# Block-product (Strassen-style) scheme extended from the MLP up projection to the down projection, with the residual folded into the combination terms

A Trainium2 kernel in Tile, reviewed for correctness before it was run.

## The reference

~~~python
import jax, jax.numpy as jnp
from jax import lax
import numpy as np
D_MODEL = 2048
BATCH = 1
SEQ = 256
DEPTH = 1
CHUNK = 64
HG_HEADS = 8
HG_DK = 128
HG_DV = 128
HG_WIDTH = HG_HEADS * HG_DV
AT_HEADS = 16
AT_DH = 64
AT_WIDTH = AT_HEADS * AT_DH
LEFT_CHUNKS = 8
BAND = (LEFT_CHUNKS + 1) * CHUNK
REL_CLIP = 256
N_REL = 2 * REL_CLIP + 1
D_FF = 4 * D_MODEL
N_BRANCH = 2
EPS = 1e-6
D_IN = 4 * HG_WIDTH + 3 * AT_WIDTH + N_BRANCH * D_MODEL
SPLIT_POINTS = (HG_WIDTH, 2 * HG_WIDTH, 3 * HG_WIDTH, 4 * HG_WIDTH,
                4 * HG_WIDTH + AT_WIDTH, 4 * HG_WIDTH + 2 * AT_WIDTH, 4 * HG_WIDTH + 3 * AT_WIDTH)
kernel_name = "hybrid_hgrn2_chunkattn_gated_block"
def rms_norm(x, w):
    xf = x.astype(jnp.float32)
    y = xf * lax.rsqrt(jnp.mean(xf * xf, axis=-1, keepdims=True) + EPS)
    return (y * w.astype(jnp.float32)).astype(x.dtype)
def hgrn2_scan(q, k, v, log_g):
    B, H, T, DK = q.shape
    DV = v.shape[-1]
    nc = T // CHUNK
    def to_chunks(a):
        return a.reshape(B, H, nc, CHUNK, a.shape[-1]).transpose(2, 0, 1, 3, 4)
    causal = jnp.tril(jnp.ones((CHUNK, CHUNK), dtype=bool))
    def step(S, inp):
        qc, kc, vc, gc = inp
        b = jnp.cumsum(gc, axis=2)
        o_inter = jnp.einsum('bhtk,bhkv->bhtv', qc * jnp.exp(b), S)
        diff = b[:, :, :, None, :] - b[:, :, None, :, :]
        decay = jnp.exp(jnp.where(causal[:, :, None], diff, -jnp.inf))
        scores = jnp.einsum('bhtk,bhtsk,bhsk->bhts', qc, decay, kc)
        o_intra = jnp.einsum('bhts,bhsv->bhtv', scores, vc)
        b_last = b[:, :, -1:, :]
        S_new = jnp.exp(b_last[:, :, 0, :])[..., None] * S + jnp.einsum(
            'bhsk,bhsv->bhkv', kc * jnp.exp(b_last - b), vc)
        return S_new, o_inter + o_intra
    S0 = jnp.zeros((B, H, DK, DV), jnp.float32)
    _, o = lax.scan(step, S0, (to_chunks(q), to_chunks(k), to_chunks(v), to_chunks(log_g)))
    return o.transpose(1, 2, 0, 3, 4).reshape(B, H, T, DV)
def chunk_band_attention(q, k, v, rel_bias):
    B, H, T, Dh = q.shape
    nc = T // CHUNK
    pad = LEFT_CHUNKS * CHUNK
    kp = jnp.pad(k, ((0, 0), (0, 0), (pad, 0), (0, 0)))
    vp = jnp.pad(v, ((0, 0), (0, 0), (pad, 0), (0, 0)))
    idx = (jnp.arange(nc) * CHUNK)[:, None] + jnp.arange(BAND)[None, :]
    kb = kp[:, :, idx, :]
    vb = vp[:, :, idx, :]
    qc = q.reshape(B, H, nc, CHUNK, Dh)
    valid = idx >= pad
    t = jnp.arange(CHUNK)
    j = jnp.arange(BAND)
    rel = t[:, None] + pad - j[None, :]
    rel_idx = jnp.clip(rel, -REL_CLIP, REL_CLIP) + REL_CLIP
    bias = rel_bias[:, rel_idx].astype(jnp.float32)
    s = jnp.einsum('bhnqd,bhnkd->bhnqk', qc, kb).astype(jnp.float32) * (Dh ** -0.5) + bias[:, None]
    s = jnp.where(valid[:, None, :], s, -jnp.inf)
    p = jax.nn.softmax(s, axis=-1).astype(v.dtype)
    o = jnp.einsum('bhnqk,bhnkd->bhnqd', p, vb)
    return o.reshape(B, H, T, Dh)
def mixer_block(u, w_in, lb, hg_norm_w, rel_bias, w_branch_a, w_branch_b, w_out):
    B, T, _ = u.shape
    z = u @ w_in
    hq, hf, hi, hg, aq, ak, av, gates = jnp.split(z, SPLIT_POINTS, axis=-1)
    def to_heads(a, h):
        return a.reshape(B, T, h, -1).transpose(0, 2, 1, 3)
    f = jax.nn.sigmoid(hf.astype(jnp.float32))
    g = lb + (1.0 - lb) * f
    log_g = jnp.log(g)
    kk = 1.0 - g
    q = jax.nn.silu(hq.astype(jnp.float32)) * (HG_DK ** -0.5)
    o = hgrn2_scan(to_heads(q, HG_HEADS), to_heads(kk, HG_HEADS),
                   to_heads(hi.astype(jnp.float32), HG_HEADS), to_heads(log_g, HG_HEADS))
    o = o.transpose(0, 2, 1, 3)
    o = rms_norm(o, hg_norm_w) * jax.nn.silu(hg.reshape(B, T, HG_HEADS, HG_DV).astype(jnp.float32))
    y_a = o.reshape(B, T, HG_WIDTH).astype(u.dtype)
    ya = chunk_band_attention(to_heads(aq, AT_HEADS), to_heads(ak, AT_HEADS),
                              to_heads(av, AT_HEADS), rel_bias)
    y_b = ya.transpose(0, 2, 1, 3).reshape(B, T, AT_WIDTH)
    gate_a, gate_b = jnp.split(jax.nn.sigmoid(gates), 2, axis=-1)
    merged = gate_a * (y_a @ w_branch_a) + gate_b * (y_b @ w_branch_b)
    return merged @ w_out
def setup_inputs(seed: int = 0) -> dict:
    key = jax.random.key(seed)
    ks = jax.random.split(key, 13)
    f32 = jnp.float32
    x = jax.random.normal(ks[0], (BATCH, SEQ, D_MODEL), f32)
    w_in = jax.random.normal(ks[1], (DEPTH, D_MODEL, D_IN), f32) * D_MODEL ** -0.5
    lb_logits = jax.random.normal(ks[2], (DEPTH + 1, HG_WIDTH), f32)
    hg_norm_w = 1.0 + 0.02 * jax.random.normal(ks[3], (DEPTH, HG_DV), f32)
    rel_bias = 0.1 * jax.random.normal(ks[4], (DEPTH, AT_HEADS, N_REL), f32)
    w_branch_a = jax.random.normal(ks[5], (DEPTH, HG_WIDTH, D_MODEL), f32) * HG_WIDTH ** -0.5
    w_branch_b = jax.random.normal(ks[6], (DEPTH, AT_WIDTH, D_MODEL), f32) * AT_WIDTH ** -0.5
    w_out = jax.random.normal(ks[7], (DEPTH, D_MODEL, D_MODEL), f32) * D_MODEL ** -0.5
    norm_mix_w = 1.0 + 0.02 * jax.random.normal(ks[8], (DEPTH, D_MODEL), f32)
    norm_mlp_w = 1.0 + 0.02 * jax.random.normal(ks[9], (DEPTH, D_MODEL), f32)
    w_up = jax.random.normal(ks[10], (DEPTH, D_MODEL, D_FF), f32) * D_MODEL ** -0.5
    w_down = jax.random.normal(ks[11], (DEPTH, D_FF, D_MODEL), f32) * D_FF ** -0.5
    norm_final_w = 1.0 + 0.02 * jax.random.normal(ks[12], (D_MODEL,), f32)
    return {"x": x, "w_in": w_in, "lb_logits": lb_logits, "hg_norm_w": hg_norm_w,
            "rel_bias": rel_bias, "w_branch_a": w_branch_a, "w_branch_b": w_branch_b,
            "w_out": w_out, "norm_mix_w": norm_mix_w, "norm_mlp_w": norm_mlp_w,
            "w_up": w_up, "w_down": w_down, "norm_final_w": norm_final_w}
def reference(x, w_in, lb_logits, hg_norm_w, rel_bias, w_branch_a, w_branch_b, w_out,
              norm_mix_w, norm_mlp_w, w_up, w_down, norm_final_w):
    lb_all = jnp.cumsum(jax.nn.softmax(lb_logits.astype(jnp.float32), axis=0), axis=0)
    h = x
    for l in range(DEPTH):
        h = h + mixer_block(rms_norm(h, norm_mix_w[l]), w_in[l], lb_all[l], hg_norm_w[l],
                            rel_bias[l], w_branch_a[l], w_branch_b[l], w_out[l])
        u = rms_norm(h, norm_mlp_w[l])
        h = h + jnp.square(jax.nn.relu(u @ w_up[l])) @ w_down[l]
    return rms_norm(h, norm_final_w)
_drawn_inputs = setup_inputs
def setup_inputs(seed=0):
    import zlib
    import numpy as np
    out = dict(_drawn_inputs(seed))
    spreads = {}
    factors = {'hg_norm_w': 21.624,
     'rel_bias': 44.645,
     'norm_mix_w': 5.431,
     'norm_mlp_w': 14.59,
     'norm_final_w': 24.835}
    for name, (base, spread) in spreads.items():
        noise = np.random.default_rng([zlib.crc32(name.encode()), seed]).standard_normal(out[name].shape)
        drawn = base * np.exp(spread * noise) if base else spread * noise
        out[name] = __import__('jax').numpy.asarray(drawn.astype(out[name].dtype))
    for name, factor in factors.items():
        out[name] = (out[name] * factor).astype(out[name].dtype)
    return out
~~~

## The kernel before

This version passed the check below.

Parts that the change does not touch are left out, as marked.

~~~python
from contextlib import ExitStack
import concourse.bass as bass
import concourse.tile as tile
from concourse import mybir
from concourse._compat import with_exitstack
from concourse.masks import make_identity
F32 = mybir.dt.float32
F32R = mybir.dt.float32r
I32 = mybir.dt.int32
AF = mybir.ActivationFunctionType
ALU = mybir.AluOpType
AX = mybir.AxisListType
PSUM = bass.MemoryType.PSUM
P = 128
T = 256
NM = T // P
D = 2048
KD = D // P
FF = 8192
NC = 512
CH = 64
EPS = 1e-6
HG = 1024
DK = 128
NH = 4
NEG = -1e30
LN_MIN = 2.0 ** -64
C_HQ, C_HF, C_AQ, C_AK, C_GA, C_GB = 0, HG, 2 * HG, 3 * HG, 4 * HG, 4 * HG + D
C_HI, C_HG, C_AV = 0, HG, 2 * HG
# ... lines 30 to 37 left out
def tile_hybrid_block(
    ctx: ExitStack,
    tc: tile.TileContext,
    x, x_t, cols, w_in_t, w_in_n, hg_norm_w, rel_bias, w_branch_a, w_branch_b,
    w_out, w_up, w_down, norm_final_w, out,
):
    nc = tc.nc
    x, out = x[0], out[0]
    rel_bias = rel_bias[0]
    const = ctx.enter_context(tc.tile_pool(name="const", bufs=1))
    apool = ctx.enter_context(tc.tile_pool(name="apool", bufs=8))
    small = ctx.enter_context(tc.tile_pool(name="small", bufs=4))
    wpool_cm = tc.tile_pool(name="wpool", bufs=1)
    wpool = wpool_cm.__enter__()
    ps_cms = [tc.tile_pool(name=n, bufs=2, space=PSUM) for n in ("ps_acc", "ps_tp", "ps_sm")]
    ps_acc, ps_tp, ps_sm = [cm.__enter__() for cm in ps_cms]
    vt = const.tile([P, 48], F32, name="vt")
    nc.scalar.dma_start(vt, cols)
    wmix, wmlp = vt[:, 0:16], vt[:, 16:32]
    ident = const.tile([P, P], F32, name="ident")
    make_identity(nc, ident)
    ones = const.tile([P, 1], F32, name="ones")
    nc.gpsimd.memset(ones, 1.0)
    warm = const.tile([P, P], F32, name="warm")
    ps_warm = ps_sm.tile([P, P], F32, name="ps_warm", tag="sm")
# ... lines 63 to 66 left out
    mhalf = const.tile([P, 32], F32, name="mhalf")
    nc.gpsimd.memset(mhalf[:, 0:4], -0.5)
    room = small.tile([P, 8], F32, name="room", tag="room", bufs=1)
    nc.gpsimd.memset(room, 0.0)
    def split(hi, lo, src, copy=None):
        (copy or nc.scalar.copy)(hi, src)
        nc.vector.tensor_tensor(lo, src, hi.bitcast(F32), op=ALU.subtract)
    def rsqrt(dst, ssq, n, width):
        ms = small.tile([P, width], F32, name="ms", tag=f"ms{width}")
        nc.vector.tensor_scalar(ms, ssq, 1.0 / n, EPS, op0=ALU.mult, op1=ALU.add)
        nc.gpsimd.tensor_tensor(dst, ms, mhalf[:, :width], op=ALU.pow)
    def new_act(what):
        return apool.tile([P, 4, 2, T], F32R, name=f"act_{what}", tag="act")
    def transpose4(src, what):
        tp = ps_tp.tile([P, 4, P], F32, name=f"tp_{what}", tag="tp")
# ... lines 82 to 84 left out
    def weights(w, n0, nkt, ncols, what, pieces=None, kt0=0, beside=0):
# ... lines 86 to 88 left out
        for k0 in range(0, nkt, kpr):
            raw = wpool.tile([P, 4 * NC], F32, name=f"raw_{what}_{k0}", tag="raw", bufs=3)
            narrow = w.shape[-1] < ncols
            if narrow:
                nb, k8 = ncols // T, (kt0 + k0) % 8
                nc.sync.dma_start(raw.rearrange("p (c a n) -> p c a n", c=nb, n=T),
                                  w[n0 // T:n0 // T + nb, (kt0 + k0) // 8, :, k8:k8 + kpr, :].rearrange("c p a n -> p c a n"))
                raw = raw.rearrange("p (c a n) -> p a c n", c=nb, n=T)
            else:
                raw = raw.rearrange("p (a n) -> p a n", n=ncols)
            def load(a, n):
                (nc.scalar if k0 + a < beside else nc.sync).dma_start(raw[:, a:a + n, :], w[n0 // ncols, (kt0 + k0) // kpr, :, a:a + n, :])
            if not pieces and not narrow:
                load(0, kpr)
            for i in range(0, kpr, half):
                wh = wpool.tile([P, 2 * NC], F32R, name=f"wh_{what}_{k0 + i}", tag="wh", bufs=4)
                wl = wpool.tile([P, 2 * NC], F32R, name=f"wl_{what}_{k0 + i}", tag="wl", bufs=4)
# ... lines 106 to 108 left out
                while a < half:
                    n = pieces.pop(0) if pieces else half
                    if n < half:
                        load(i + a, n)
                    with tc.high_priority(offset=2000):
                        dst = [w_[:, a:a + n].rearrange("p a (c n) -> p a c n", n=T) if narrow else w_[:, a:a + n]
                               for w_ in (wh, wl)]
                        split(*dst, raw[:, i + a:i + a + n], nc.vector.tensor_copy if n == 1 and not beside else None)
                    for j in range(a, a + n):
                        yield k0 + i + j, wh[:, j, :], wl[:, j, :]
                    a += n
    def new_acc(what):
        return ps_acc.tile([P, 2, NC], F32, name=f"acc_{what}", tag="acc")
    def gemm(lhs, w, n0, nkt, what, tail=0, kt0=0):
        acc = [new_acc(f"{what}_{m}")[:, 0, :] for m in range(NM)] if tail else new_acc(what)
        part = (lambda m: acc[m]) if tail else (lambda m: acc[:, m, :])
        def mm(m, kt, wh, wl):
            h = lhs[kt // 4][:, kt % 4, 0, m * P:(m + 1) * P]
            lo = lhs[kt // 4][:, kt % 4, 1, m * P:(m + 1) * P]
            nc.tensor.matmul(part(m), h, wh, start=kt == 0, stop=False)
            nc.tensor.matmul(part(m), h, wl, start=False, stop=False)
            nc.tensor.matmul(part(m), lo, wh, start=False, stop=kt == nkt - 1)
        held = []
        for kt, wh, wl in weights(w, n0, nkt, NC, what, kt0=kt0):
            if kt >= nkt - tail:
                held.append((kt, wh, wl))
                continue
            for m in range(NM):
                mm(m, kt, wh, wl)
# ... lines 138 to 140 left out
        return acc
    def gemm_t(rhs, w, n0, nkt, what):
        acc = new_acc(what)
        for a in weights(w, n0, nkt, T, what):
            mm_t(acc, rhs, nkt, *a)
        return acc
# ... lines 147 to 156 left out
    def add_parts(dst, acc):
        with tc.high_priority(offset=2000):
            nc.scalar.copy(dst, acc[:, :, T:])
            nc.vector.tensor_tensor(dst, acc[:, :, 0:T], dst, op=ALU.add)
    hpool_cm = tc.tile_pool(name="hpool", bufs=1, reuse_waits="tile")
    hp = hpool_cm.__enter__()
    def h2(what, bufs=10):
        return hp.tile([P, 2, T], F32, name=what, tag="h2", bufs=bufs)
    xT = [new_act(f"x{c}") for c in range(4)]
    accs = [new_acc("hf0"), new_acc("hq0")]
    ws = [weights(w_in_t, C_HF, KD, T, "hf0", (1, 1) + (2,) * 7),
          weights(w_in_t, C_HQ, KD, T, "hq0", (1, 1) + (2,) * 7, beside=4)]
    steps = [1, 1] + [2] * (KD // 2 - 1)
    starts = [sum(steps[:i]) for i in range(len(steps))]
    xsq = small.tile([P, NM], F32, name="xsq", tag="xsq", bufs=1)
    def squares(m):
        xr = apool.tile([P, D], F32, name=f"xr{m}", tag="act")
# ... lines 174 to 176 left out
    for kt, n in zip(starts, steps):
# ... lines 178 to 180 left out
        with tc.high_priority(offset=2000):
            for j in range(n):
                g, hi = wmix[:, kt + j:kt + j + 1], xT[c][:, a + j, 0, :]
                if kt < 2:
                    nc.vector.tensor_scalar(hi, xw[:, j, :], g, None, op0=ALU.mult)
                else:
                    nc.scalar.activation(hi, xw[:, j, :], AF.Copy, scale=g)
                nc.vector.scalar_tensor_tensor(xT[c][:, a + j, 1, :], xw[:, j, :], g, hi.bitcast(F32),
                                               op0=ALU.mult, op1=ALU.subtract)
        for i in range(2):
            while done[i] < kt + n:
                mm_t(accs[i], xT, KD, *next(ws[i]))
                done[i] += 1
    def rows(factors, what):
        wide = small.tile([P, NM, P], F32, name=f"wide_{what}", tag="wide", bufs=2)
        nc.vector.tensor_copy(wide, bc(factors, 2, P))
        tp = ps_tp.tile([P, NM, P], F32, name=f"tp_{what}", tag="tp")
        for m in range(NM):
            nc.tensor.transpose(tp[:, m, :], wide[:, m, :], ident)
        r = const.tile([P, T], F32, name=f"rows_{what}")
# ... lines 201 to 203 left out
    lb = const.tile([P, 8], F32, name="lb")
    omlb = const.tile([P, 8], F32, name="omlb")
    lm = const.tile([P, 8], F32, name="lm")
    e01 = const.tile([P, 2, 8], F32, name="e01")
    nc.vector.tensor_tensor(lm, l0, l1, op=ALU.max)
    nc.vector.tensor_tensor(e01[:, 0, :], l0, lm, op=ALU.subtract)
    nc.vector.tensor_tensor(e01[:, 1, :], l1, lm, op=ALU.subtract)
    nc.scalar.activation(e01, e01, AF.Exp)
    nc.vector.tensor_tensor(lm, e01[:, 0, :], e01[:, 1, :], op=ALU.add)
    nc.vector.reciprocal(lm, lm)
    nc.vector.tensor_tensor(lb, e01[:, 0, :], lm, op=ALU.mult)
    nc.vector.tensor_scalar(omlb, lb, -1.0, 1.0, op0=ALU.mult, op1=ALU.add)
    def band(v, pattern, top):
        nc.gpsimd.memset(v, 1.0)
# ... lines 218 to 221 left out
    LEVELS = (2, 8, 32)
    mask1 = const.tile([P, 64], F32, name="mask1")
    band(mask1, [[-2, 64]], 1)
    masks = const.tile([P, len(LEVELS), 192], F32, name="masks")
# ... lines 226 to 229 left out
    reset = const.tile([P, 2 * T], F32, name="reset")
    nc.gpsimd.memset(reset, 1.0)
    nc.gpsimd.memset(reset.rearrange("p (c t) -> p c t", t=CH)[:, :, 0:1], 0.0)
    hgw = const.tile([P, DK], F32, name="hgw")
    nc.gpsimd.dma_start(hgw, bass.AP(tensor=hg_norm_w.tensor, offset=hg_norm_w.offset, ap=[[0, P], [1, DK]]))
    c128 = const.tile([P, 2, 4], F32, name="c128")
# ... lines 236 to 238 left out
    add_parts(z0, accs[1])
    acc_f1 = gemm_t(xT, w_in_t, C_HF + T, KD, "hf1")
    for m in range(NM):
        squares(m)
    rstd = const.tile([P, NM], F32, name="rstd")
    rsqrt(rstd, xsq, D, NM)
    rstd_t = rows(rstd, "rstd")
    rstd8_t = const.tile([P, T], F32, name="rstd8_t")
    nc.vector.tensor_scalar(rstd8_t, rstd_t, 0.125, None, op0=ALU.mult)
    f1, z1 = h2("f1"), h2("zq1")
    add_parts(f1, acc_f1)
    add_parts(z1, gemm_t(xT, w_in_t, C_HQ + T, KD, "hq1"))
    def z_t(col, what, dst, factor, acc=None):
        add_parts(dst, acc or gemm_t(xT, w_in_t, col, KD, what))
        nc.vector.tensor_tensor(dst, dst, bc(factor, 1, 2), op=ALU.mult)
        return dst
    def hf_pair(u, f):
        nc.vector.tensor_tensor(f, f, bc(rstd_t, 1, 2), op=ALU.mult)
        nc.scalar.activation(f, f, AF.Sigmoid)
        for h in range(2):
            hh = 2 * u + h
            nc.vector.tensor_scalar(f[:, h, :], f[:, h, :], omlb[:, hh:hh + 1], lb[:, hh:hh + 1],
                                    op0=ALU.mult, op1=ALU.add)
        kk = h2(f"kk{u}")
        nc.vector.tensor_scalar(kk, f, -1.0, 1.0, op0=ALU.mult, op1=ALU.add)
        nc.vector.tensor_scalar(f, f, LN_MIN, None, op0=ALU.max)
        lg = h2(f"lg{u}")
        nc.scalar.activation(lg, f, AF.Ln)
        b = h2(f"b{u}")
        nc.vector.tensor_tensor_scan(b.rearrange("p h t -> p (h t)"), reset,
                                     lg.rearrange("p h t -> p (h t)"), 0.0, ALU.mult, ALU.add)
        return f, kk, b
    def hq_pair(u, z, g):
# ... lines 272 to 274 left out
        q = hp.tile([P, 2, NM, 192], F32, name=f"q{u}", tag="q", bufs=2)
        half = lambda a: a.rearrange("p h (m t) -> p h m t", t=P)
        nc.vector.scalar_tensor_tensor(q[:, :, :, 0:P], half(z), DK ** -0.5, half(s), op0=ALU.mult, op1=ALU.mult)
        odd = lambda a: a.rearrange("p h m (j u) -> p h m j u", u=2)[:, :, :, :, 1]
        for h in range(2):
            nc.vector.tensor_tensor(q[:, h, :, P:], odd(q[:, :, :, 0:P])[:, h], odd(half(g))[:, h], op=ALU.mult)
        return q
    def v_chunk(g):
        acc = gemm(xT, w_in_n, C_HI + g * NC, KD, f"hi{g}")
        vs = []
        for m in range(NM):
            v = hp.tile([P, NC], F32, name=f"v{g}{m}", tag="tok", bufs=5)
# ... lines 287 to 289 left out
    def hg_chunk(g):
        acc = gemm(xT, w_in_n, C_HG + g * NC, KD, f"hg{g}")
        gws = []
        for m in range(NM):
            s = hp.tile([P, NC], F32, name=f"gw{g}{m}", tag="tok", bufs=5)
# ... lines 295 to 300 left out
    def hgrn_scores(n, kk, b, q):
        sd = hp.tile([P, 2, NM, P], F32, name=f"sd{n}", tag="sd", bufs=2)
        for h in range(2):
            ps = ps_sm.tile([P, NM, 192], F32, name=f"ps{n}_1{h}", tag="sm")
# ... lines 305 to 309 left out
        for i, B in enumerate(LEVELS):
            npar = 2 * T // (4 * B)
            blocks = lambda a: a.rearrange("p h t -> p (h t)").rearrange("p (n v b) -> p n v b", v=4, b=B)
            bv = blocks(b)
            end = bv[:, :, :, B - 1]
            el = hp.tile([P, npar, 4, B], F32, name=f"el{n}_{B}", tag="e", bufs=2)
            nc.vector.tensor_tensor(el, bc(end, 3, B), bv, op=ALU.subtract)
            nc.scalar.activation(el, el, AF.Exp)
            kl = hp.tile([P, npar, 4, B], F32, name=f"kl{n}_{B}", tag="kl", bufs=3)
            nc.vector.tensor_tensor(kl, blocks(kk), el, op=ALU.mult)
            er = hp.tile([P, npar, 4, B], F32, name=f"er{n}_{B}", tag="e", bufs=2)
            rr = small.tile([P, npar, 4], F32, name=f"rr{n}_{B}", tag=f"rr{B}", bufs=2)
            if B < CH // 2:
                nc.vector.tensor_tensor(er[:, :, 1:4, :], bv[:, :, 1:4, :], bc(end[:, :, 0:3], 3, B), op=ALU.subtract)
                nc.scalar.activation(er[:, :, 1:4, :], er[:, :, 1:4, :], AF.Exp)
                nc.vector.tensor_tensor(rr[:, :, 1:3], end[:, :, 1:3], end[:, :, 0:2], op=ALU.subtract)
                nc.scalar.activation(rr[:, :, 1:3], rr[:, :, 1:3], AF.Exp)
            else:
                two = lambda a, j: a.rearrange("p n (w j) b -> p n w j b", j=2)[:, :, :, j, :]
                nc.vector.tensor_tensor(two(er, 1), two(bv, 1), bc(two(bv, 0)[:, :, :, B - 1], 3, B), op=ALU.subtract)
                nc.scalar.activation(two(er, 1), two(er, 1), AF.Exp)
                nc.scalar.activation(two(er, 0), two(bv, 0), AF.Exp)
                nc.vector.tensor_copy(rr, er[:, :, :, B - 1])
            qr = hp.tile([P, npar, 6, B], F32, name=f"qr{n}_{B}", tag="qr", bufs=2)
            wide = lambda a, k: a.rearrange("p (a n) k b -> p a n (k b)", n=32 // B)[:, :, :, k]
            qv = q[:, :, :, 0:P].rearrange("p h m t -> p (h m) t").rearrange("p a (n w) -> p a n w", w=4 * B)
            nc.vector.tensor_tensor(wide(qr, slice(0, 3 * B)), qv[:, :, :, B:], wide(er, slice(B, 4 * B)), op=ALU.mult)
# ... lines 337 to 340 left out
            for h in range(2):
                ps = ps_sm.tile([P, NM, 192], F32, name=f"ps{n}_{B}{h}", tag="sm")
# ... lines 343 to 349 left out
                for d0, k0, k1 in ((1, 0, 3), (2, 3, 5), (3, 5, 6)):
                    k = slice(k0 * B, k1 * B)
                    nc.vector.copy_predicated(dst[:, :, :, d0 * B:], bc(mask[:, :, k], 1, NM), src[:, :, :, k])
        heads = lambda a: a.rearrange("p (h m) v b -> p h m v b", m=NM)
        r = rr.rearrange("p (h m) v -> p h m v", m=NM)
        r0, r1 = r[:, :, 0, :], r[:, :, 1, :]
        d128 = small.tile([P, 2, 4], F32, name=f"d128{n}", tag="d128", bufs=2)
# ... lines 357 to 362 left out
        kc = hp.tile([P, 2, 4, 32], F32, name=f"kc{n}", tag="kc", bufs=1)
        nc.vector.tensor_tensor(kc, heads(kl)[:, :, 0], bc(c128, 3, 32), op=ALU.mult)
        ql = hp.tile([P, 2, 4, 32], F32, name=f"ql{n}", tag="ql", bufs=1)
        nc.vector.tensor_tensor(ql[:, :, 0, :], q[:, :, 1, 0:32], heads(er)[:, :, 1, 0, :], op=ALU.mult)
        nc.vector.tensor_tensor(ql[:, :, 1:4, :], heads(qr)[:, :, 1, 0:3, :], bc(d128[:, :, 1:4], 3, 32), op=ALU.mult)
        ps = ps_sm.tile([P, 2, P], F32, name=f"ps{n}_128", tag="sm")
# ... lines 369 to 371 left out
        so = hp.tile([P, 2, P], F32, name=f"so{n}", tag="so", bufs=2)
# ... lines 373 to 375 left out
    def hgrn_out(g, h0, sc, vs, gws):
# ... lines 377 to 380 left out
        for m in range(NM):
            po = ps_sm.tile([P, 2, DK], F32, name=f"po{n}{m}", tag="sm")
# ... lines 383 to 387 left out
            o = hp.tile([P, 2, DK], F32, name=f"o{n}{m}", tag="o", bufs=4)
            sq = hp.tile([P, 2, DK], F32, name=f"osq{n}{m}", tag="osq", bufs=1)
            s2 = small.tile([P, 2], F32, name=f"os{n}{m}", tag="os")
            nc.scalar.activation(sq, po, AF.Square)
            nc.vector.tensor_reduce(s2, sq, axis=AX.X, op=ALU.add)
            ro = small.tile([P, 2], F32, name=f"ro{n}{m}", tag="ro")
            rsqrt(ro, s2, DK, 2)
# ... lines 395 to 399 left out
        def finish():
            for m in range(NM):
                tp = ps_tp.tile([P, 2, P], F32, name=f"tpo{n}{m}", tag="tp")
# ... lines 403 to 406 left out
    def fq(u):
        if u == 0:
            f, z = f0, z0
        elif u == 1:
            f, z = f1, z1
        else:
            f, z = h2(f"f{u}"), h2(f"zq{u}")
            add_parts(f, gemm_t(xT, w_in_t, C_HF + u * T, KD, f"hf{u}"))
            add_parts(z, gemm_t(xT, w_in_t, C_HQ + u * T, KD, f"hq{u}"))
        g, kk, b = hf_pair(u, f)
        return kk, b, hq_pair(u, z, g)
    out0 = out1 = None
    for g in range(2):
        ya.append(new_act(f"ya{g}"))
# ... lines 421 to 427 left out
        gws = hg_chunk(g)
        s1 = hgrn_scores(u + 1, *a1)
        out0 = hgrn_out(g, 0, s0, vs, gws)
        def out1(g=g, s1=s1, vs=vs, gws=gws, out0=out0):
            finish = hgrn_out(g, 2, s1, vs, gws)
            out0()
            finish()
    acc_q0 = gemm_t(xT, w_in_t, C_AQ, KD, "aq00")
    out1()
    hpool_cm.__exit__(None, None, None)
    bpool_cm = tc.tile_pool(name="bpool", bufs=1, reuse_waits="tile")
    bp = bpool_cm.__enter__()
    yb = []
    def qk_chunk(col, what, factor, acc=None):
        return z_t(col, what, bp.tile([P, 2, T], F32, name=f"{what}T", tag="qk", bufs=6), factor, acc)
    def attn_head(g, j, pr, qT, kT):
        hd = g * 8 + 2 * pr + j
        r = slice(64 * j, 64 * j + 64)
        bias = bp.tile([P, T], F32, name=f"bias{hd}", tag="bias", bufs=3)
# ... lines 447 to 449 left out
        ps = ps_sm.tile([P, 3 * P], F32, name=f"s{hd}", tag="sm")
        nc.tensor.matmul(ps[:, 0:P], qT[r, 0:P], kT[r, 0:P], start=True, stop=True)
        nc.tensor.matmul(ps[:, P:], qT[r, P:T], kT[r, :], start=True, stop=True)
        s = bp.tile([P, 3 * P], F32, name=f"sb{hd}", tag="s", bufs=2)
        nc.vector.tensor_tensor(s[:, 0:P], ps[:, 0:P], rev(bias[:, 0:P]), op=ALU.add)
        nc.vector.tensor_tensor(s[:, P:], ps[:, P:], rev(bias), op=ALU.add)
        mx = small.tile([P, 2], F32, name=f"mx{hd}", tag="mx")
        nc.vector.tensor_reduce(mx[:, 0:1], s[:, 0:P], axis=AX.X, op=ALU.max, negate=True)
        nc.vector.tensor_reduce(mx[:, 1:2], s[:, P:], axis=AX.X, op=ALU.max, negate=True)
        sums = small.tile([P, 2], F32, name=f"sum{hd}", tag="sums")
        nc.scalar.activation(s[:, 0:P], s[:, 0:P], AF.Exp, bias=mx[:, 0:1], accum_out=sums[:, 0:1])
        nc.scalar.activation(s[:, P:], s[:, P:], AF.Exp, bias=mx[:, 1:2], accum_out=sums[:, 1:2])
        rs = small.tile([P, 2], F32, name=f"rs{hd}", tag="rs")
        nc.vector.reciprocal(rs, sums)
        tp = ps_tp.tile([P, 3, P], F32, name=f"tpp{hd}", tag="tp")
        for i in range(3):
            nc.tensor.transpose(tp[:, i, :], s[:, i * P:(i + 1) * P], ident)
        pt = bp.tile([P, 3, P], F32, name=f"pt{hd}", tag="pt", bufs=4)
        nc.scalar.copy(pt, tp)
        return pt, rs
    def attn_values(g, pr, hds, vs):
        hi, lo = yb[g][:, :, 0, :], yb[g][:, :, 1, :]
        po = ps_sm.tile([P, NM, 2, 64], F32, name=f"pa{g}{pr}", tag="sm")
# ... lines 473 to 477 left out
        o = bp.tile([P, NM, 2, 64], F32, name=f"oa{g}{pr}", tag="oa", bufs=2)
        for j, (pt, rs) in enumerate(hds):
            for m in range(NM):
                nc.vector.tensor_scalar(o[:, m, j, :], po[:, m, j, :], rs[:, m:m + 1], None, op0=ALU.mult)
        def finish():
            tp = ps_tp.tile([P, NM, P], F32, name=f"tpa{g}{pr}", tag="tp")
# ... lines 484 to 487 left out
    def gate_chunk(col, what):
        acc = gemm(xT, w_in_t, col, KD, what)
        gate = []
        for m in range(NM):
            s = bp.tile([P, NC], F32, name=f"gate_{what}{m}", tag="gate", bufs=16)
# ... lines 493 to 495 left out
    for g in range(2):
        qT = [qk_chunk(C_AQ + g * NC + i * T, f"aq{g}{i}", rstd8_t, None if g or i else acc_q0) for i in range(2)]
        kT = [qk_chunk(C_AK + g * NC + i * T, f"ak{g}{i}", rstd_t) for i in range(2)]
        acc = gemm(xT, w_in_n, C_AV + g * NC, KD, f"av{g}")
        vs = []
        for m in range(NM):
            v = bp.tile([P, NC], F32, name=f"av{g}{m}", tag="av", bufs=4)
            nc.scalar.activation(v, acc[:, m, :], AF.Copy, scale=rstd[:, m:m + 1])
            vs.append(v)
        yb.append(new_act(f"yb{g}"))
        hds, fin = None, None
        for pr in range(5):
            last, lastfin = hds, fin
            if pr < 4:
                hds = [attn_head(g, j, pr, qT[pr // 2][:, pr % 2, :], kT[pr // 2][:, pr % 2, :]) for j in range(2)]
            if last:
                fin = attn_values(g, pr - 1, last, vs)
            if lastfin:
                lastfin()
# ... lines 515 to 524 left out
    for n in range(4):
        for y, w, gate, what in ((ya, w_branch_a, ga[n], "ba"), (yb, w_branch_b, gb[n], "bb")):
            acc = gemm(y, w, n * NC, 8, f"{what}{n}")
            for m in range(NM):
                nc.vector.tensor_tensor(gate[m], acc[:, m, :], gate[m], op=ALU.mult)
            if what == "ba" and n:
                turn(n - 1)
        for m in range(NM):
            nc.vector.tensor_tensor(ga[n][m], ga[n][m], gb[n][m], op=ALU.add)
    turn(3)
    bpool_cm.__exit__(None, None, None)
    wpool_cm.__exit__(None, None, None)
    for cm in ps_cms[::-1]:
        cm.__exit__(None, None, None)
    mp = ctx.enter_context(tc.tile_pool(name="mpool", bufs=1, reuse_waits="tile"))
    RT, WB, TB = 8, 6, 9
    sp = ctx.enter_context(tc.tile_pool(name="spool", bufs=1, reuse_waits="tile"))
    ps_k = ctx.enter_context(tc.tile_pool(name="ps_k", bufs=7, space=PSUM, reuse_waits="tile"))
    ps_tp = ctx.enter_context(tc.tile_pool(name="ps_tp2", bufs=1, space=PSUM, reuse_waits="tile"))
    def piece(w, n0, kt, q, what):
        raw = sp.tile([P, 2 * NC], F32, name=f"raw_{what}", tag="rt", bufs=RT)
        if w.shape[-1] < NC:
            nb = NC // T
            src = w[n0 // T:n0 // T + nb, kt // 8, :, kt % 8:kt % 8 + q, :].rearrange("c p a n -> p c a n")
            nc.sync.dma_start(raw[:, :q * NC].rearrange("p (c a n) -> p c a n", c=nb, n=T), src)
        else:
            nc.sync.dma_start(raw[:, :q * NC].rearrange("p (a n) -> p a n", n=NC), w[n0 // NC, kt // 4, :, kt % 4:kt % 4 + q, :])
        return raw[:, :q * NC]
    def parts(raw, w, q, what):
        made = [sp.tile([P, 2 * NC], F32R, name=f"{n}_{what}", tag=n, bufs=WB)[:, :q * NC] for n in ("wh", "wl")]
# ... lines 555 to 561 left out
    def bank(what):
        return ps_k.tile([P, NC], F32, name=f"acc_{what}", tag="k")
    def mm3(acc, hi, lo, wh, wl, first, last):
        nc.tensor.matmul(acc, hi, wh, start=first, stop=False)
        nc.tensor.matmul(acc, hi, wl, start=False, stop=False)
        nc.tensor.matmul(acc, lo, wh, start=False, stop=last)
    def lhs_of(lhs, kt, m):
        return [lhs[kt // 4][:, kt % 4, u, m * P:(m + 1) * P] for u in range(2)]
    def gemm2(lhs, w, n0, what, kt0=0, tail=0):
        acc = [bank(f"{what}{m}") for m in range(NM)]
        held = []
        def mm(m, k, wh, wl):
            for a in range(2):
                mm3(acc[m], *lhs_of(lhs, k + a, m), wh[:, a], wl[:, a], k + a == 0, k + a == KD - 1)
        for k in range(0, KD, 2):
            ps = (k, *parts(piece(w, n0, kt0 + k, 2, f"{what}{k}"), w, 2, f"{what}{k}"))
            if k >= KD - tail:
                held.append(ps)
                continue
            for m in range(NM):
                mm(m, *ps)
        for m in range(NM):
            for ps in held:
                mm(m, *ps)
        return acc
    def combos(lhs, n, what):
        full = []
        for j in range(2):
            f = mp.tile([P, n, T], F32, name=f"full_{what}{j}", tag="full", bufs=2)
            nc.vector.tensor_tensor(f, lhs[j][:, :n, 0, :].bitcast(F32), lhs[j][:, :n, 1, :].bitcast(F32), op=ALU.add)
            full.append(f)
        a11, a21 = full[0][:, :, :P], full[0][:, :, P:]
        a12, a22 = full[1][:, :, :P], full[1][:, :, P:]
        made = {}
        s = {i: mp.tile([P, n, P], F32, name=f"s{i}_{what}", tag="tmp", bufs=TB) for i in (5, 2, 4, 7)}
        nc.vector.tensor_tensor(s[5], a22, a21, op=ALU.subtract)
        nc.vector.scalar_tensor_tensor(s[2], s[5], -1.0, a11, op0=ALU.mult, op1=ALU.subtract)
        nc.vector.tensor_tensor(s[4], a12, s[2], op=ALU.add)
        nc.vector.tensor_tensor(s[7], a11, a21, op=ALU.subtract)
        for i in (5, 7, 2, 4):
            t = mp.tile([P, n, 2, P], F32R, name=f"S{i}_{what}", tag=f"S{i}", bufs=1)
            split(t[:, :, 0, :], t[:, :, 1, :], s[i])
            made[i] = t
        return made
    def gemm_s(lhs, S, w, n0, groups, what, kt0=0, between=None):
        n1 = n0 + NC
        b = {i: bank(f"{what}p{i}") for i in ("1", "5", "7", "6", "11", "12", "21")}
        j = 0
        nS = sum(groups)
        for q in groups:
            B = {}
            for i, (n, k) in {"22": (n1, 4 + j), "12": (n1, j), "11": (n0, j), "21": (n0, 4 + j)}.items():
                B[i] = piece(w, n, kt0 + k, q, f"{what}{i}_{j}")
            def add(dst, a, c):
                with tc.high_priority(offset=2000):
                    nc.vector.tensor_tensor(B[dst], B[a], B[c], op=ALU.add)
            def product(i, lh, src, n):
                wh, wl = parts(B[src], w, q, f"{what}{n}_{j}")
                for a in range(q):
                    mm3(b[i], *lh(j + a), wh[:, a], wl[:, a], j + a == 0, i in "1567" and j + a == nS - 1)
            def of(m, jj):
                return lambda k: lhs_of(lhs, k + 4 * jj, m)
            def comb(i):
                return lambda k: [S[i][:, k, u, :] for u in range(2)]
            product("1", of(0, 0), "11", "p1")
            product("12", comb(4), "22", "p3")
            add("22", "12", "22")
            add("12", "11", "12")
            product("5", comb(5), "12", "p5")
            product("7", comb(7), "22", "p7")
            add("11", "22", "11")
            product("6", comb(2), "11", "p6")
            product("11", of(0, 1), "21", "p2")
            add("21", "11", "21")
            product("21", of(1, 1), "21", "p4")
            j += q
        tmp = lambda n: mp.tile([P, NC], F32, name=f"{n}_{what}", tag="tmp", bufs=TB)
        s1, X, W, Y, Z = (tmp(n) for n in ("s1", "sx", "sw", "sy", "sz"))
        nc.scalar.copy(s1, b["1"])
        nc.vector.tensor_tensor(X, b["6"], s1, op=ALU.add)
        nc.vector.tensor_tensor(W, b["5"], X, op=ALU.add)
        nc.vector.tensor_tensor(Y, b["7"], X, op=ALU.add)
        nc.vector.tensor_tensor(Z, b["7"], W, op=ALU.add)
        if between:
            between()
        b["22"] = bank(f"{what}p8")
        rest = []
        for k, stop in ((nS, 4), (4 + nS, KD)):
            while k < stop:
                q = 1 if k % 2 else 2
                rest.append((k, q))
                k += q
        for k, q in rest:
            end = k + q == KD
            for n in range(2):
                wh, wl = parts(piece(w, n0 + n * NC, kt0 + k, q, f"{what}r{n}_{k}"), w, q, f"{what}r{n}_{k}")
                for m in range(NM):
                    i = "12"[m] + "12"[n]
                    for a in range(q):
                        mm3(b[i], *lhs_of(lhs, k + a, m), wh[:, a], wl[:, a], i == "22" and (k, a) == (nS, 0), end and a == q - 1)
        return [(0, 0, b["11"], s1, ALU.add), (1, 0, b["21"], Y, ALU.add), (0, 1, b["12"], W, ALU.subtract), (1, 1, b["22"], Z, ALU.subtract)]
    groups = (2,)
    h1 = [[None] * NM for _ in range(4)]
    ssq2 = small.tile([P, NM, 4], F32, name="ssq2", tag="ssq2")
    hT = []
    for n in range(4):
        for m in range(NM):
            t = mp.tile([P, NC], F32, name=f"h1_{n}_{m}", tag="h1", bufs=8)
            nc.scalar.dma_start(t, x[m * P:(m + 1) * P, n * NC:(n + 1) * NC])
            h1[n][m] = t
        acc = gemm2(mT, w_out, n * NC, f"wo{n}")
        hT.append(new_act(f"h{n}"))
        hi, lo = hT[n][:, :, 0, :], hT[n][:, :, 1, :]
        for m in range(NM):
            t = h1[n][m]
            nc.vector.tensor_tensor(t, acc[m], t, op=ALU.add)
            tp = transpose4(t, f"h{n}{m}")
            tmp = mp.tile([P, 4, P], F32, name=f"hw_{n}_{m}", tag="tmp", bufs=TB)
            nc.vector.tensor_tensor(tmp, tp, bc(wmlp[:, 4 * n:4 * n + 4], 2, P), op=ALU.mult)
            split(hi[:, :, m * P:(m + 1) * P], lo[:, :, m * P:(m + 1) * P], tmp)
            junk = mp.tile([P, NC], F32, name=f"hsq_{n}_{m}", tag="tmp", bufs=TB)
            nc.scalar.activation(junk, t, AF.Square, accum_out=ssq2[:, m, n:n + 1])
        if n == 1:
            S = combos(hT, sum(groups), "h")
    ssum2 = small.tile([P, NM], F32, name="ssum2", tag="ssum")
    nc.vector.tensor_reduce(ssum2, ssq2, axis=AX.X, op=ALU.add)
    rstd2 = const.tile([P, NM], F32, name="rstd2")
    rsqrt(rstd2, ssum2, D, NM)
    ssq3 = small.tile([P, NM, 4], F32, name="ssq3", tag="ssq3")
    ssum3 = small.tile([P, NM], F32, name="ssum3", tag="ssum")
    rstd3 = const.tile([P, NM], F32, name="rstd3")
    NQ = 4
    for qd in range(NQ):
        last = qd == NQ - 1
        uT = []
        pend = []
        def turn():
            c, rs = pend.pop(0)
            uT.append(new_act(f"u{qd}{c}"))
            hi, lo = uT[-1][:, :, 0, :], uT[-1][:, :, 1, :]
            for m in range(NM):
                tp = transpose4(rs[m], f"u{qd}{c}{m}")
                split(hi[:, :, m * P:(m + 1) * P], lo[:, :, m * P:(m + 1) * P], tp)
        for c in range(0, 4, 2):
            rs = {}
            for m, n, acc, t, op in gemm_s(hT, S, w_up, qd * (FF // NQ) + c * NC, groups, f"up{qd}{c}",
                                           between=lambda: [turn() for _ in list(pend)]):
                with tc.high_priority(offset=2000):
                    nc.vector.tensor_tensor(t, acc, t, op=op)
                nc.scalar.activation(t, t, AF.Relu, scale=rstd2[:, m:m + 1])
                nc.scalar.activation(t, t, AF.Square)
                rs[m, n] = t
            for n in range(2):
                pend.append((c + n, [rs[m, n] for m in range(NM)]))
        while pend:
            turn()
        if last:
            wf = apool.tile([P, D], F32, name="wf", tag="act")
            nc.scalar.dma_start(wf, bass.AP(tensor=norm_final_w.tensor, offset=norm_final_w.offset, ap=[[0, P], [1, D]]))
        for n in range(4):
            end = last and n == 3
            acc = gemm2(uT, w_down, n * NC, f"dn{qd}{n}", kt0=qd * KD, tail=8 if end else 0)
            for m in range(NM):
                t = h1[n][m]
                nc.vector.tensor_tensor(t, acc[m], t, op=ALU.add)
                if not last:
                    continue
                junk = mp.tile([P, NC], F32, name=f"ysq_{n}_{m}", tag="tmp", bufs=TB)
                nc.scalar.activation(junk, t, AF.Square, accum_out=ssq3[:, m, n:n + 1])
                if not end:
                    nc.vector.tensor_tensor(t, t, wf[:, n * NC:(n + 1) * NC], op=ALU.mult)
                    continue
                nc.vector.tensor_reduce(ssum3[:, m:m + 1], ssq3[:, m, :], axis=AX.X, op=ALU.add)
                rsqrt(rstd3[:, m:m + 1], ssum3[:, m:m + 1], D, 1)
                f = rstd3[:, m:m + 1]
                for i in range(4):
                    t = h1[i][m]
                    if i == 3:
                        nc.vector.scalar_tensor_tensor(t, t, f, wf[:, i * NC:(i + 1) * NC], op0=ALU.mult, op1=ALU.mult)
                    elif i == 2:
                        nc.vector.tensor_scalar(t, t, f, None, op0=ALU.mult)
                    else:
                        nc.scalar.activation(t, t, AF.Copy, scale=f)
                    (nc.sync if i % 2 else nc.scalar).dma_start(out[m * P:(m + 1) * P, i * NC:(i + 1) * NC], t)
_INS = ["x", "x_t", "cols", "w_in_t", "w_in_n", "hg_norm_w", "rel_bias", "w_branch_a", "w_branch_b", "w_out",
        "w_up", "w_down", "norm_final_w"]
_OUTS = [((1, 256, 2048), "float32")]
def kernel(**inputs):
    import numpy as _np
    import concourse.bacc as _bacc
    import concourse.tile as _tile
    from concourse import mybir as _mybir
    from concourse.bass_utils import run_bass_kernel_spmd as _run
    nc = _bacc.Bacc("TRN2", target_bir_lowering=False, num_devices=1)
    arrays, args = {}, []
    inputs = {n: _np.asarray(a) for n, a in inputs.items()}
    inputs["x_t"] = inputs["x"][0].T.reshape(16, 128, 256).transpose(1, 0, 2)
    inputs["cols"] = _np.concatenate([inputs[n].reshape(16, 128).T for n in ("norm_mix_w", "norm_mlp_w", "lb_logits")], 1)
    def tiles(w, ncols):
        k, n = w.shape
        kpr = 4 * NC // ncols
        return w.reshape(k // (P * kpr), kpr, P, n // ncols, ncols).transpose(3, 0, 2, 1, 4)
    w = inputs["w_in"][0]
    inputs["w_in_t"] = tiles(_np.concatenate([w[:, 0:2 * HG], w[:, 4 * HG:6 * HG], w[:, 7 * HG:]], 1), T)
    inputs["w_in_n"] = tiles(_np.concatenate([w[:, 2 * HG:4 * HG], w[:, 6 * HG:7 * HG]], 1), NC)
    for name, ncols in (("w_branch_a", T), ("w_branch_b", T), ("w_out", NC), ("w_up", T), ("w_down", NC)):
        inputs[name] = tiles(inputs[name][0], ncols)
    for name in _INS:
        a = _np.ascontiguousarray(inputs[name])
        arrays[f"in_{name}_dram"] = a
        args.append(nc.dram_tensor(f"in_{name}_dram", a.shape, _mybir.dt.from_np(a.dtype), kind="ExternalInput").ap())
    for i, (shape, dtype) in enumerate(_OUTS):
        dt = _mybir.dt.from_np(_np.dtype(dtype))
        args.append(nc.dram_tensor(f"out_{i}_dram", shape, dt, kind="ExternalOutput").ap())
# ... lines 776 to 781 left out
~~~

## The change

The MLP up projection already saves matmuls by running part of its contraction through the seven-product scheme in `gemm_s`, with stationary combinations built by `combos`. This change applies the same scheme to the down projection. For each quarter it builds `Su` from `uT`, runs `gemm_s` on pairs of output column blocks, and folds the residual `h1` into the terms `s1`, `Y`, `W`, `Z` through the new `fold` argument, so that one vector operation evacuates each bank. The last two column blocks of the last quarter stay on `gemm2`, which keeps the short tail before the final norm.

~~~diff
--- before.py
+++ after.py
@@ -602,9 +602,9 @@
             t = mp.tile([P, n, 2, P], F32R, name=f"S{i}_{what}", tag=f"S{i}", bufs=1)
             split(t[:, :, 0, :], t[:, :, 1, :], s[i])
             made[i] = t
         return made
-    def gemm_s(lhs, S, w, n0, groups, what, kt0=0, between=None):
+    def gemm_s(lhs, S, w, n0, groups, what, kt0=0, between=None, fold=None):
         n1 = n0 + NC
         b = {i: bank(f"{what}p{i}") for i in ("1", "5", "7", "6", "11", "12", "21")}
         j = 0
         nS = sum(groups)
@@ -641,8 +641,11 @@
         nc.vector.tensor_tensor(X, b["6"], s1, op=ALU.add)
         nc.vector.tensor_tensor(W, b["5"], X, op=ALU.add)
         nc.vector.tensor_tensor(Y, b["7"], X, op=ALU.add)
         nc.vector.tensor_tensor(Z, b["7"], W, op=ALU.add)
+        if fold:
+            for m, n, t, op in ((0, 0, s1, ALU.add), (1, 0, Y, ALU.add), (0, 1, W, ALU.subtract), (1, 1, Z, ALU.subtract)):
+                nc.vector.tensor_tensor(t, t, fold(m, n), op=op)
         if between:
             between()
         b["22"] = bank(f"{what}p8")
         rest = []
@@ -659,9 +662,9 @@
                     i = "12"[m] + "12"[n]
                     for a in range(q):
                         mm3(b[i], *lhs_of(lhs, k + a, m), wh[:, a], wl[:, a], i == "22" and (k, a) == (nS, 0), end and a == q - 1)
         return [(0, 0, b["11"], s1, ALU.add), (1, 0, b["21"], Y, ALU.add), (0, 1, b["12"], W, ALU.subtract), (1, 1, b["22"], Z, ALU.subtract)]
-    groups = (2,)
+    groups, dgroups = (2,), (2,)
     h1 = [[None] * NM for _ in range(4)]
     ssq2 = small.tile([P, NM, 4], F32, name="ssq2", tag="ssq2")
     hT = []
     for n in range(4):
@@ -686,8 +689,19 @@
     ssum2 = small.tile([P, NM], F32, name="ssum2", tag="ssum")
     nc.vector.tensor_reduce(ssum2, ssq2, axis=AX.X, op=ALU.add)
     rstd2 = const.tile([P, NM], F32, name="rstd2")
     rsqrt(rstd2, ssum2, D, NM)
+    def down(uT, Su, qd, last):
+        for n0 in (0, 2):
+            if last and n0:
+                for n in (2, 3):
+                    acc = gemm2(uT, w_down, n * NC, f"dn{qd}{n}", kt0=qd * KD, tail=8 if n == 3 else 0)
+                    for m in range(NM):
+                        yield n, m, acc[m], None, None
+                continue
+            for m, n, acc, t, op in gemm_s(uT, Su, w_down, n0 * NC, dgroups, f"dn{qd}{n0}", kt0=qd * KD,
+                                           fold=lambda m, n: h1[n0 + n][m]):
+                yield n0 + n, m, acc, t, op
     ssq3 = small.tile([P, NM, 4], F32, name="ssq3", tag="ssq3")
     ssum3 = small.tile([P, NM], F32, name="ssum3", tag="ssum")
     rstd3 = const.tile([P, NM], F32, name="rstd3")
     NQ = 4
@@ -717,14 +731,17 @@
             turn()
         if last:
             wf = apool.tile([P, D], F32, name="wf", tag="act")
             nc.scalar.dma_start(wf, bass.AP(tensor=norm_final_w.tensor, offset=norm_final_w.offset, ap=[[0, P], [1, D]]))
-        for n in range(4):
-            end = last and n == 3
-            acc = gemm2(uT, w_down, n * NC, f"dn{qd}{n}", kt0=qd * KD, tail=8 if end else 0)
-            for m in range(NM):
-                t = h1[n][m]
-                nc.vector.tensor_tensor(t, acc[m], t, op=ALU.add)
+        Su = combos(uT, sum(dgroups), f"u{qd}")
+        for n, m, acc, t, op in down(uT, Su, qd, last):
+                end = last and n == 3
+                r = h1[n][m]
+                if t is not None:
+                    nc.vector.tensor_tensor(r, acc, t, op=op)
+                else:
+                    nc.vector.tensor_tensor(r, acc, r, op=ALU.add)
+                t = r
                 if not last:
                     continue
                 junk = mp.tile([P, NC], F32, name=f"ysq_{n}_{m}", tag="tmp", bufs=TB)
                 nc.scalar.activation(junk, t, AF.Square, accum_out=ssq3[:, m, n:n + 1])
~~~

## The check

The check is the build for the chip, then a run in the instruction-level simulator with its race detector on. The run must end, and the outputs must be finite and agree with the reference within bounds. The ways it can end:

A. it passes
B. a data race: two accesses to the same memory (SBUF, PSUM or DRAM) that nothing orders, a PSUM bank conflict among them
C. a semaphore race: a wait that different increments can meet, or an increment or clear that is not ordered with a wait and can change what the wait sees
D. deadlock or hang: instructions wait on each other for ever, whether the build finds the cycle, the simulator stops, or the run times out
E. NaN or inf turns up in an output or on the way
F. wrong values: finite, but they differ from the reference by more than the check allows
G. a read of memory that was never written or still holds another tile's data, or an access out of bounds
H. the build refuses the kernel: no space, an operand or instruction that the hardware rules do not allow, or a check of the builder such as low-precision accumulation
I. the chip stops the program with an error

## The review, before the run

**Algebra of the fold.** The returned operations are `b11 + s1`, `b21 + Y`, `b12 - W` and `b22 - Z`. The fold does `s1 + h1`, `Y + h1`, `W - h1` and `Z - h1`, so each result gains `+h1`. `X` reads `s1`, and `Z` reads `W`, before either is folded in place. Safe.

**Indices.** `fold(m, n)` picks `h1[n0 + n][m]`, and the lambda runs inside the call, while `n0` is current. `piece` takes the wide branch for `w_down`, with `kt // 4` and `kt % 4`. For `kt0 = qd*16` and offsets 0 and 4, two k-tiles stay inside one block of four. The rest loop covers k = 2..3 and 6..15, so with the four product tiles all 16 are used once. Safe.

**PSUM.** `ps_k` has 7 banks. `gemm_s` opens seven, and `b["22"]` takes the slot of "1", "5", "7" or "6" once the copy to `s1` or the `X`, `W`, `Y`, `Z` operations have read it. No new bank is needed. `start` is set once per bank, and each bank holds one group. Safe.

**Final norm.** `end` is true only for n = 3 of the last quarter. By then `ssq3[:, m, 0:3]` is written, and column 3 is written just before the reduce. Safe.

**SBUF space.** No new tag or larger shape appears: "full", "tmp" and "S5/S7/S2/S4" are reused with `n = 2`. The pool does not grow. That leads to the doubtful place.

**Slots of the combination tiles (least trust).** `combos` allocates `mp.tile([P, n, 2, P], F32R, name=f"S{i}_{what}", tag=f"S{i}", bufs=1)`. Before the change it ran once, with `S = combos(hT, sum(groups), "h")`. Those four tiles fill the only slot of each tag. They are read by `gemm_s(hT, S, w_up, ...)` in every quarter, so their last reader is in `qd = 3`.

Now `Su = combos(uT, sum(dgroups), f"u{qd}")` runs in each quarter with the same four tags. `S{i}` has one slot, but from quarter 0 to quarter 3 two tiles are live: `S{i}_h` and `S{i}_u{qd}`.

Follow quarter 0. The first write of `S5_u0` is the `split` in `combos`, and it must wait until `S5_h` is released. That release waits for every accessor of `S5_h`, including the matmuls of `product("5", comb(5), ...)` in the up projections of quarters 1, 2 and 3.

Those matmuls cannot move ahead of the down projection of quarter 0:

- Banks of tag "k" are first written in code order. Down-0's bank "12" is first written by `product("12", comb(4), "22", "p3")`, which needs `S4_u0`. The banks of up-1 come after it.
- The weight tiles "rt", "wh" and "wl" follow the same order.
- `apool` has 8 slots: four `hT` and four `uT`. The `uT` of quarter 1 needs the slots of quarter 0's `uT`, which down-0 still reads. Up-1's results would also pile up in the nine "tmp" slots.

The cycle is therefore `S4_u0` → release of `S4_h` → matmuls of up-1..3 → banks and act slots held behind down-0 → `S4_u0`. Reordering cannot break it, because the cycle is made of slots and true dependencies. Tile's dependency tracking makes the reuse wait, so stale data is not read. The scheduler runs out of ready work during the build. Separate tags for the two families, or `bufs=2`, would break this cycle if the space allows.

**Numerics.** The fp32r hi/lo splitting is the one already used in the up projection, and only four of 16 k-tiles per product take the scheme. Low risk, and never reached.

Chances: A 4%, B 1%, C 0%, D 91%, E 0%, F 1%, G 1%, H 2%, I 0%.
Forecast: D

## The result

The version deadlocked.

~~~text
DeadlockException: Deadlock detected!
Tile S5_u0_6959 (needed by I-6960, InstTensorCopy from kernel.py::72) is waiting for a slot of tag 'S5' of pool 'mpool' (bufs=1); all of that tag's slots are held by S5_h_5860.
Tile S2_u0_6965 (needed by I-6966, InstTensorCopy from kernel.py::72) is waiting for a slot of tag 'S2' of pool 'mpool' (bufs=1); all of that tag's slots are held by S2_h_5866.
Tile S7_u0_6962 (needed by I-6963, InstTensorCopy from kernel.py::72) is waiting for a slot of tag 'S7' of pool 'mpool' (bufs=1); all of that tag's slots are held by S7_h_5863.
Tile S4_u0_6968 (needed by I-6969, InstTensorCopy from kernel.py::72) is waiting for a slot of tag 'S4' of pool 'mpool' (bufs=1); all of that tag's slots are held by S4_h_5869.
Tile wh_dn00r0_2_7077 (needed by I-7079, InstTensorCopy from kernel.py::72) is waiting for a slot of tag 'wh' of pool 'spool' (bufs=6); all of that tag's slots are held by wh_dn00p2_0_7039, wh_dn00p3_0_6996, wh_dn00p4_0_7050, wh_dn00p5_0_7008, wh_dn00p6_0_7029, wh_dn00p7_0_7018.
Tile raw_dn00r0_12_7219 (needed by I-7220, InstDMACopy from kernel.py::551) is waiting for a slot of tag 'rt' of pool 'spool' (bufs=8); all of that tag's slots are held by raw_dn00r0_10_7183, raw_dn00r0_2_7075, raw_dn00r0_6_7111, raw_dn00r0_8_7147, raw_dn00r1_10_7201, raw_dn00r1_2_7093, raw_dn00r1_6_7129, raw_dn00r1_8_7165.
If the tiles on a line above must be live at the same time, raise bufs= for their tag or give some of them another tag.
  line 793, in kernel: with _tile.TileContext(nc) as tc:
~~~

## The repair

A later version passed the same check. Against the failing version:

~~~diff
--- before.py
+++ after.py
@@ -531,19 +531,19 @@
                 turn(n - 1)
         for m in range(NM):
             nc.vector.tensor_tensor(ga[n][m], ga[n][m], gb[n][m], op=ALU.add)
     turn(3)
     bpool_cm.__exit__(None, None, None)
     wpool_cm.__exit__(None, None, None)
     for cm in ps_cms[::-1]:
         cm.__exit__(None, None, None)
     mp = ctx.enter_context(tc.tile_pool(name="mpool", bufs=1, reuse_waits="tile"))
-    RT, WB, TB = 8, 6, 9
+    RT, WB, TB = 7, 6, 9
     sp = ctx.enter_context(tc.tile_pool(name="spool", bufs=1, reuse_waits="tile"))
     ps_k = ctx.enter_context(tc.tile_pool(name="ps_k", bufs=7, space=PSUM, reuse_waits="tile"))
     ps_tp = ctx.enter_context(tc.tile_pool(name="ps_tp2", bufs=1, space=PSUM, reuse_waits="tile"))
     def piece(w, n0, kt, q, what):
         raw = sp.tile([P, 2 * NC], F32, name=f"raw_{what}", tag="rt", bufs=RT)
         if w.shape[-1] < NC:
             nb = NC // T
             src = w[n0 // T:n0 // T + nb, kt // 8, :, kt % 8:kt % 8 + q, :].rearrange("c p a n -> p c a n")
             nc.sync.dma_start(raw[:, :q * NC].rearrange("p (c a n) -> p c a n", c=nb, n=T), src)
@@ -581,31 +581,31 @@
             for m in range(NM):
                 mm(m, *ps)
         for m in range(NM):
             for ps in held:
                 mm(m, *ps)
         return acc
     def combos(lhs, n, what):
         full = []
         for j in range(2):
-            f = mp.tile([P, n, T], F32, name=f"full_{what}{j}", tag="full", bufs=2)
+            f = mp.tile([P, n, T], F32, name=f"full_{what}{j}", tag="tmp", bufs=TB)
             nc.vector.tensor_tensor(f, lhs[j][:, :n, 0, :].bitcast(F32), lhs[j][:, :n, 1, :].bitcast(F32), op=ALU.add)
             full.append(f)
         a11, a21 = full[0][:, :, :P], full[0][:, :, P:]
         a12, a22 = full[1][:, :, :P], full[1][:, :, P:]
         made = {}
         s = {i: mp.tile([P, n, P], F32, name=f"s{i}_{what}", tag="tmp", bufs=TB) for i in (5, 2, 4, 7)}
         nc.vector.tensor_tensor(s[5], a22, a21, op=ALU.subtract)
         nc.vector.scalar_tensor_tensor(s[2], s[5], -1.0, a11, op0=ALU.mult, op1=ALU.subtract)
         nc.vector.tensor_tensor(s[4], a12, s[2], op=ALU.add)
         nc.vector.tensor_tensor(s[7], a11, a21, op=ALU.subtract)
         for i in (5, 7, 2, 4):
-            t = mp.tile([P, n, 2, P], F32R, name=f"S{i}_{what}", tag=f"S{i}", bufs=1)
+            t = mp.tile([P, n, 2, P], F32R, name=f"S{i}_{what}", tag=f"S{i}{what[0]}", bufs=1)
             split(t[:, :, 0, :], t[:, :, 1, :], s[i])
             made[i] = t
         return made
     def gemm_s(lhs, S, w, n0, groups, what, kt0=0, between=None, fold=None):
         n1 = n0 + NC
         b = {i: bank(f"{what}p{i}") for i in ("1", "5", "7", "6", "11", "12", "21")}
         j = 0
         nS = sum(groups)
         for q in groups:
@@ -710,35 +710,39 @@
         uT = []
         pend = []
         def turn():
             c, rs = pend.pop(0)
             uT.append(new_act(f"u{qd}{c}"))
             hi, lo = uT[-1][:, :, 0, :], uT[-1][:, :, 1, :]
             for m in range(NM):
                 tp = transpose4(rs[m], f"u{qd}{c}{m}")
                 split(hi[:, :, m * P:(m + 1) * P], lo[:, :, m * P:(m + 1) * P], tp)
+        Su = {}
+        def turns():
+            while pend:
+                turn()
+            if len(uT) == 2:
+                Su.update(combos(uT, sum(dgroups), f"u{qd}"))
         for c in range(0, 4, 2):
             rs = {}
             for m, n, acc, t, op in gemm_s(hT, S, w_up, qd * (FF // NQ) + c * NC, groups, f"up{qd}{c}",
-                                           between=lambda: [turn() for _ in list(pend)]):
+                                           between=turns):
                 with tc.high_priority(offset=2000):
                     nc.vector.tensor_tensor(t, acc, t, op=op)
                 nc.scalar.activation(t, t, AF.Relu, scale=rstd2[:, m:m + 1])
                 nc.scalar.activation(t, t, AF.Square)
                 rs[m, n] = t
             for n in range(2):
                 pend.append((c + n, [rs[m, n] for m in range(NM)]))
-        while pend:
-            turn()
+        turns()
         if last:
             wf = apool.tile([P, D], F32, name="wf", tag="act")
             nc.scalar.dma_start(wf, bass.AP(tensor=norm_final_w.tensor, offset=norm_final_w.offset, ap=[[0, P], [1, D]]))
-        Su = combos(uT, sum(dgroups), f"u{qd}")
         for n, m, acc, t, op in down(uT, Su, qd, last):
                 end = last and n == 3
                 r = h1[n][m]
                 if t is not None:
                     nc.vector.tensor_tensor(r, acc, t, op=op)
                 else:
                     nc.vector.tensor_tensor(r, acc, r, op=ALU.add)
                 t = r
                 if not last:
~~~

## Which parts matter

Each of these was run through the same check:

- the repair without its part at lines 730 to 735 (from `while pend:`) of the failing version: passed the check
- only the part of the repair at lines 602 to 602 (from `t = mp.tile([P, n, 2, P], F32R, name=f"S{i}_{what}", tag=f"S{i}", bufs`) of the failing version: was refused by the build ("ValueError: Not enough space for pool "spool" with 80 kb per partition, max_allocated=0 in MemoryType.SB. There was 75.21875 kb per partition left /   Pool allocated at kernel.py:541 /   line 794, in kernel: tile_hybrid_block(tc, *args)")
- the repair without its part at lines 540 to 540 (from `RT, WB, TB = 8, 6, 9`) of the failing version: was refused by the build ("ValueError: Not enough space for pool "spool" with 80 kb per partition, max_allocated=0 in MemoryType.SB. There was 79.21875 kb per partition left /   Pool allocated at kernel.py:541 /   line 798, in kernel: tile_hybrid_block(tc, *args)")
- the repair without its part at lines 590 to 590 (from `f = mp.tile([P, n, T], F32, name=f"full_{what}{j}", tag="full", bufs=2`) of the failing version: was refused by the build ("ValueError: Not enough space for pool "spool" with 76 kb per partition, max_allocated=0 in MemoryType.SB. There was 75.21875 kb per partition left /   Pool allocated at kernel.py:541 /   line 798, in kernel: tile_hybrid_block(tc, *args)")
- only the part of the repair at lines 540 to 540 (from `RT, WB, TB = 8, 6, 9`) of the failing version: deadlocked, as before
- only the part of the repair at lines 590 to 590 (from `f = mp.tile([P, n, T], F32, name=f"full_{what}{j}", tag="full", bufs=2`) of the failing version: deadlocked, as before

## Why

**The fault.** `combos` gives its results the tags `S5`, `S7`, `S2` and `S4`, each with one slot: `tag=f"S{i}", bufs=1`. It used to run once, for `S = combos(hT, sum(groups), "h")`. The change adds `Su = combos(uT, sum(dgroups), f"u{qd}")` inside the quarter loop, so two families share one slot per tag.

**Code order.** The holder comes first: `S5_h` is written in the `w_out` loop at `n == 1`. The up projection of quarter 0 reads it. The waiter is next: `S5_u0`, whose first write is the copy in `split` (line 72, `(copy or nc.scalar.copy)(hi, src)`). The down projection of quarter 0 reads that tile. After it come the up projections of quarters 1 to 3, through `gemm_s(hT, S, w_up, ...)`, which read `S5_h` again. So `S5_u0` waits for a release that depends on readers standing later in the code.

**Why those readers cannot run early.** The message shows the weight stream stuck inside the first down call.

- All six `wh` slots hold `dn00` products p2 to p7. Products p3, p5, p6 and p7 take `comb(...)`, so they need the missing `S4_u0`, `S5_u0`, `S2_u0` and `S7_u0`.
- Products p2 and p4 need no combination tile. Their banks of tag `k` are first written after bank "12" of p3, which would hold them back. This is an inference; the message does not say it.
- `wh_dn00r0_2` therefore has no slot, so eight raw tiles, for k = 2, 6, 8 and 10 with both n, stay in `rt`. `raw_dn00r0_12` waits behind them.
- The weights of quarter 1 use `rt` and `wh` after these, so its products cannot start and `S5_h` is never released.

**The cure.** Line 602 becomes `tag=f"S{i}{what[0]}"`, so the `h` and `u` families have separate slots. One slot is enough for each. `S` is written once, and each quarter's `Su` is last read in that quarter's down projection, before the next `Su` in code order. This removes the shared slot rather than silencing the check.

**Space.** Line 602 alone was refused by the build. Four more tags of 2·2·128·4 = 2048 bytes cost 8 KiB per partition. `spool` needs 8·4 for `rt` plus 2·6·4 for `wh` and `wl`, which is 80 KiB, against 75.21875 left.

- `RT = 7` lowers the need to 76.
- Moving `full` to the `tmp` tag frees two tiles of 2 KiB, leaving 79.21875.
- Without either one the build refuses: 80 against 79.21875, or 76 against 75.21875.
- Alone, each of the two still deadlocks, so they only make room.

**Not part of the cure.** The repair passed without its part at lines 730 to 735, so the change there is not needed. It belongs with `turns`, which moves `combos` into the `between` call of the second up projection. The inserted `def turns` and `between=turns` were not tested separately. Lines 602, 540 and 590 together, without any of `turns`, should pass, but this was not run. The `fold` argument and the residual arithmetic stay as they were in the repair and have nothing to do with the deadlock.

## On a chip

Nothing reaches a chip from this version, because the exception is raised while the kernel is built and no program comes out. Had the same waits been placed by hand, they could never be satisfied, and the Trainium skill's page on debugging hangs lists an unsatisfiable set of waits as a cause of kernel hangs; this was not run.

## The review in hindsight

The review was right, in mechanism as well as letter. The deciding step was to ask who still reads the old tile when the tag is written again: "`S{i}` has one slot, but from quarter 0 to quarter 3 two tiles are live". It placed the last reader of `S5_h` in the up projection of `qd = 3`, after the new writer in code order. The four `S` lines of the message show each `u0` tile waiting for the slot that the `h` tile holds; they do not name the readers.

It then did the second necessary step and checked whether the later readers could be moved ahead. Its remark that "rt", "wh" and "wl" follow the same order agrees with the message, where `rt` and `wh` are filled by `dn00` tiles; `wl` is not named there. Its points about the banks of tag "k", `apool` and the "tmp" slots are sound as reasoning, but the message does not name those tags, so they stay unconfirmed.

It suggested separate tags "if the space allows". The runs show that space was the real limit on the repair: the new tags alone were refused, and both space savings were needed.

## What to carry to other kernels

When a helper that allocates tiles under fixed tags gets a second call site, list for each tag the last reader of the earlier call's tile and place it in code order against the new first write. If a reader comes later and the tag has too few slots for both tiles, check whether other shared tags, such as weight buffers, keep that reader behind code that needs the new tile; if so, the waits form a cycle and the build will deadlock. Before giving the families separate tags, add up the bytes per partition, since here the new tags alone no longer fitted.
